# A change to a kernel

A Trainium2 kernel in Tile for eight cores. Each change is traced through the code before it is run; then its result is given, and at the end why.

## The inputs

From the reference program:

~~~python
D_MODEL = 1024
BATCH = 1
SEQ = 256
DEPTH = 2
CHUNK = 64
Q_BLOCK = 128
N_A_LAYERS = DEPTH // 2
N_B_LAYERS = DEPTH - N_A_LAYERS
DIFF_HEAD_DIM = 64
DIFF_V_DIM = 2 * DIFF_HEAD_DIM
DIFF_HEADS = D_MODEL // DIFF_V_DIM
DIFF_WIDTH = DIFF_HEADS * DIFF_V_DIM
MLA_NOPE_DIM = 128
MLA_ROPE_DIM = 64
MLA_V_DIM = 128
MLA_HEADS = D_MODEL // MLA_V_DIM
MLA_Q_RANK = 384
MLA_KV_RANK = 256
ROPE_BASE = 10000.0
N_EXPERTS = 32
N_GROUPS = 8
TOP_K = 2
EXPERT_FF = 256
NORM_EPS = 1e-5
DEEPNORM_ALPHA = (2 * DEPTH) ** 0.25
DEEPNORM_BETA = (8 * DEPTH) ** -0.25
kernel_name = 'hybrid_diffattn_mla_moe_deepnorm'
_drawn_inputs = setup_float32
def setup_float32(seed: int = 0) -> dict:
    key = jax.random.key(0)
    ks = jax.random.split(key, 19)
    d = D_MODEL
    def nrm(k, shape, scale):
        return jax.random.normal(k, shape, dtype=jnp.float32) * scale
    return {
        'x': nrm(ks[0], (BATCH, SEQ, d), 1.0),
        'diff_w_qkv': nrm(ks[1], (N_A_LAYERS, d, 3 * DIFF_WIDTH), d ** -0.5),
        'diff_lambda': nrm(ks[2], (N_A_LAYERS, 4, DIFF_HEAD_DIM), 0.1),
        'diff_subln_g': 1.0 + nrm(ks[3], (N_A_LAYERS, DIFF_V_DIM), 0.01),
        'diff_w_o': nrm(ks[4], (N_A_LAYERS, DIFF_WIDTH, d), DEEPNORM_BETA * DIFF_WIDTH ** -0.5),
        'mla_w_kv_a': nrm(ks[5], (d, MLA_KV_RANK + MLA_ROPE_DIM), d ** -0.5),
        'mla_kv_norm_g': 1.0 + nrm(ks[6], (MLA_KV_RANK,), 0.01),
        'mla_w_kv_b': nrm(ks[7], (MLA_KV_RANK, MLA_HEADS * (MLA_NOPE_DIM + MLA_V_DIM)), MLA_KV_RANK ** -0.5),
        'mla_w_q_a': nrm(ks[8], (N_B_LAYERS, d, MLA_Q_RANK), d ** -0.5),
        'mla_q_norm_g': 1.0 + nrm(ks[9], (N_B_LAYERS, MLA_Q_RANK), 0.01),
        'mla_w_q_b': nrm(ks[10], (N_B_LAYERS, MLA_Q_RANK, MLA_HEADS * (MLA_NOPE_DIM + MLA_ROPE_DIM)), MLA_Q_RANK ** -0.5),
        'mla_w_o': nrm(ks[11], (N_B_LAYERS, MLA_HEADS * MLA_V_DIM, d), DEEPNORM_BETA * (MLA_HEADS * MLA_V_DIM) ** -0.5),
        'router_w': nrm(ks[12], (d, N_EXPERTS), d ** -0.5),
        'router_b': nrm(ks[13], (N_EXPERTS,), 0.01),
        'moe_w_gate': nrm(ks[14], (DEPTH, N_EXPERTS, d, EXPERT_FF), d ** -0.5),
        'moe_w_up': nrm(ks[15], (DEPTH, N_EXPERTS, d, EXPERT_FF), d ** -0.5),
        'moe_w_down': nrm(ks[16], (DEPTH, N_EXPERTS, EXPERT_FF, d), DEEPNORM_BETA * EXPERT_FF ** -0.5),
        'ln_g': 1.0 + nrm(ks[17], (DEPTH, 2, d), 0.01),
        'ln_b': nrm(ks[18], (DEPTH, 2, d), 0.01),
    }
def setup_float32(seed=0):
    import zlib
    import numpy as np
    out = dict(_drawn_inputs(seed))
    spreads = {}
    factors = {'diff_subln_g': 8.0, 'mla_kv_norm_g': 8.0, 'mla_q_norm_g': 8.0}
    for name, (base, spread) in spreads.items():
        noise = np.random.default_rng([zlib.crc32(name.encode()), seed]).standard_normal(out[name].shape)
        drawn = base * np.exp(spread * noise) if base else spread * noise
        out[name] = jnp.asarray(drawn.astype(out[name].dtype))
    for name, factor in factors.items():
        out[name] = (out[name] * factor).astype(out[name].dtype)
    return out
def setup_inputs():
    return {k: jnp.asarray(v).astype(jnp.bfloat16) for k, v in setup_float32(0).items()}
~~~

## The kernel

This version passes the check below. Parts that the changes do not touch are left out, as marked.

~~~python
import math
import numpy as np
import ml_dtypes
import concourse.bass as bass
from concourse import mybir
F32 = mybir.dt.float32
BF = mybir.dt.bfloat16
F16 = mybir.dt.float16
U32 = mybir.dt.uint32
ACT = mybir.ActivationFunctionType
ALU = mybir.AluOpType
AX = mybir.AxisListType
EPS = 1e-5
ALPHA = 4.0 ** 0.25
LAM0 = 0.8 - 0.6 * math.exp(0.0)
QSCALE = 192.0 ** -0.5
GROUPS = [list(range(8))]
CAP = 64
RQ, RK = 0, 1
ISS = ((16, 99), (0, 0))
WN = (12, 12)
MB = 4
def input_shard_spec():
    c = ("core_a", "core_b", "hbm")
    return {
        "mla_w_kv_b": (None, c),
        "mla_w_q_b": (None, None, c),
        "moe_w_gate": (None, c, None, None),
        "moe_w_up": (None, c, None, None),
        "moe_w_down": (None, c, None, None),
    }
def _bias_table():
    q = np.arange(128)
    out = np.zeros((9, 128, 384), np.float32)
# ... lines 35 to 43 left out
    return out.astype(ml_dtypes.bfloat16)
def _rope_np():
    inv = 10000.0 ** (-np.arange(0, 64, 2, dtype=np.float64) / 64)
    ang = np.arange(256, dtype=np.float64)[None, :] * inv[:, None]
    c, s = np.cos(ang), np.sin(ang)
    return np.concatenate([c, c, -s, s], axis=0).astype(np.float32)
def kernel(tc, ins, outs):
# ... lines 51 to 59 left out
    with (
        tc.sbuf_pool(name="wts", bufs=1) as wp,
        tc.sbuf_pool(name="act", bufs=1) as ap,
        tc.sbuf_pool(name="work", bufs=1) as kp,
        tc.psum_pool(name="ps", bufs=1) as pp,
    ):
        def psB(shape=(128, 512), dtype=F32):
            return pp.tile(list(shape), dtype, name="psb", tag="B", bufs=7)
        def after(a, b, sync=True):
            kind = mybir.DependencyClass.Sync if sync else mybir.DependencyClass.NoSync
            why = mybir.DependencyReason.DATA if sync else mybir.DependencyReason.SCHED_ONLY
            tc.add_manual_dep(a.ins, b.ins.name, mybir.DependencyInfo(kind, why))
        def warm(n, dep, src=None):
            src = on512[:] if src is None else src
            w = pp.tile([128, 512], F32, name="warm", tag="W", bufs=1)
            f = src.shape[-1]
            for i in range(n):
                m = nc.tensor.matmul(w[:, 0:f], onesh[:], src, start=True, stop=True, skip_group_check=True)
                if i == 0 and dep is not None:
                    after(m, dep, dep.ins.engine != m.ins.engine)
            return m
        chain = []
        stream = []
        def issue(n=None, gate=None, window=4):
            for a in [stream.pop(0) for _ in range(len(stream) if n is None else min(n, len(stream)))]:
                d = nc.sync.dma_start(out=a[0], in_=a[1])
                if gate is not None:
                    after(d, gate)
                if len(a) == 2:
                    if len(chain) >= window:
                        after(d, chain[-window])
                    chain.append(d)
        onesh = wp.tile([128, 128], F16, name="onesh")
        nc.vector.memset(onesh[:], 1.0)
        onesb = wp.tile([128, 128], BF, name="onesb")
        nc.vector.memset(onesb[:], 1.0)
        ones1 = wp.tile([128, 128], F32, name="ones1")
        nc.vector.memset(ones1[:], 1.0)
        def eye(t, ones):
            nc.gpsimd.affine_select(
                out=t[:], in_=ones[:], pattern=[[1, 128]], compare_op=ALU.is_equal, fill=0.0, base=0, channel_multiplier=-1
            )
        idb = wp.tile([128, 128], BF, name="idb")
        eye(idb, onesb)
        xs = ap.tile([128, 2, 1024], BF, name="xs")
        xsrc = ins["x"][0].rearrange("(t p) d -> p t d", p=128)
        for t in range(2):
            nc.sync.dma_start(out=xs[:, t], in_=xsrc[:, t])
        wqkv = [wp.tile([128, 8, 128], BF, name=f"wqkv{j}") for j in range(3)]
        wsrc = ins["diff_w_qkv"][0].rearrange("(k p) f -> p k f", p=128)
        def load_qkv(j, c):
            nc.sync.dma_start(out=wqkv[j][:, c], in_=wsrc[:, c, bass.ds(pid_sp * 128 + j * 1024, 128)])
        load_qkv(0, slice(0, 8))
        load_qkv(1, slice(0, 4))
        load_qkv(1, slice(4, 8))
        bias0 = wp.tile([128, 384], BF, name="bias0")
        nc.sync.dma_start(out=bias0[:], in_=biasd[bass.ds(pid_sp, 1)].rearrange("o p f -> p (o f)"))
        lamt = wp.tile([128, 2, 2, 64], BF, name="lamt")
        nc.sync.dma_start(
            out=lamt[:].rearrange("p a b d -> p (a b d)"),
            in_=ins["diff_lambda"].rearrange("o a d -> (o a d)").partition_broadcast(128),
        )
        load_qkv(2, slice(0, 8))
        prow = wp.tile([96, 128], BF, name="prow")
        nc.vector.memset(prow[:], 0.0)
        lnr = wp.tile([32, 256], BF, name="lnr")
        wo = wp.tile([128, 8, 1024], BF, name="wo0", tag="wo")
        wosrc = ins["diff_w_o"][0].rearrange("(h p) d -> p h d", p=128)
        rwb = wp.tile([128, 8, 32], BF, name="rwb")
        rb = wp.tile([32, 32], BF, name="rb")
        xq = ap.tile([128, 256], BF, name="xq")
        wqa = wp.tile([128, 8, 384], BF, name="wqa")
        wkva = wp.tile([128, 8, 320], BF, name="wkva")
        csh = wp.tile([128, 32], F32, name="csh")
        c2 = wp.tile([128, 384], F32, name="c2")
        bias1 = wp.tile([128, 384], BF, name="bias1")
        wqb = wp.tile([128, 3, 192], BF, name="wqb")
        wkvb = wp.tile([128, 2, 256], BF, name="wkvb")
        moes = []
        def moe_stream(l):
            ws = [
                (
                    wp.tile([128, 8, 256], BF, name=f"wg{l}{e}", tag="wg", bufs=MB),
                    wp.tile([128, 8, 256], BF, name=f"wu{l}{e}", tag="wu", bufs=MB),
                    wp.tile([128, 2, 1024], BF, name=f"wd{l}{e}", tag="wd", bufs=MB),
                )
                for e in range(4)
            ]
            for e in range(4):
                for i, n in enumerate(("moe_w_gate", "moe_w_up")):
                    src = ins[n][l, e].rearrange("(c p) f -> p c f", p=128)
                    for j in (slice(0, 4), slice(4, 8)):
                        stream.append((ws[e][i][:, j], src[:, j]))
            for e in range(4):
                src = ins["moe_w_down"][l, e].rearrange("(j p) d -> p j d", p=128)
                for j in range(2):
                    stream.append((ws[e][2][:, j], src[:, j]))
            moes.append(ws)
        small = [
            (prow[64:65, :], ins["diff_subln_g"][:, :]),
            (prow[0:32, :], ins["ln_g"].rearrange("l i (c p) -> (l i c) p", p=128)),
            (prow[32:64, :], ins["ln_b"].rearrange("l i (c p) -> (l i c) p", p=128)),
            (prow[65:68, :], ins["mla_q_norm_g"][0].rearrange("(c p) -> c p", p=128)),
            (prow[68:70, :], ins["mla_kv_norm_g"].rearrange("(c p) -> c p", p=128)),
            (rwb[:], ins["router_w"].rearrange("(c p) e -> p c e", p=128)),
            (lnr[0:16, :], ins["ln_g"].rearrange("l i (q f) -> (l i q) f", q=4)),
            (lnr[16:32, :], ins["ln_b"].rearrange("l i (q f) -> (l i q) f", q=4)),
            (rb[:], ins["router_b"][:].partition_broadcast(32)),
        ]
        small += [(xq[32 * q : 32 * q + 32, :], ins["x"][0][bass.ds(pid_sp * 32, 32), q * 256 : q * 256 + 256]) for q in range(4)]
        for h in range(8):
            stream.append((wo[:, h], wosrc[:, h]))
            stream += [a + (0,) for a in small[h : h + 1]]
        n_wo = len(stream)
        moe_stream(0)
        for i, a in enumerate(small[8:]):
            stream.insert(n_wo + 2 * i + 1, a + (0,))
        for w, n in ((wqa, ins["mla_w_q_a"][0]), (wkva, ins["mla_w_kv_a"])):
            src = n.rearrange("(c p) f -> p c f", p=128)
            for j in (slice(0, 4), slice(4, 8)):
                stream.append((w[:, j], src[:, j]))
        stream += [
            (csh[:], cshd[bass.ds(pid_sp, 1)].rearrange("o p f -> p (o f)")),
            (wkvb[:], ins["mla_w_kv_b"].rearrange("(c p) f -> p c f", p=128)),
            (wqb[:], ins["mla_w_q_b"][0].rearrange("(c p) f -> p c f", p=128)),
            (bias1[:], biasd[8]),
            (c2[:], c2d[:, :]),
        ]
        issue(n_wo + 5)
        idf = wp.tile([128, 128], F32, name="idf")
        eye(idf, ones1)
        idh = wp.tile([128, 128], F16, name="idh")
        nc.gpsimd.tensor_copy(out=idh[:], in_=idb[:])
        esh = wp.tile([128, 2, 32], F16, name="esh")
        nc.vector.memset(esh[:], 0.0)
        blkf = wp.tile([128, 128], F32, name="blkf")
        pick = wp.tile([32, 8, 4, 32], BF, name="pick")
        pm1 = wp.tile([128, 2], F32, name="pm1")
        nc.vector.memset(pm1[:, 0:1], 1.0)
        nc.vector.memset(pm1[:, 1:2], -1.0)
        eps3 = wp.tile([128, 3], F32, name="eps3")
# ... lines 201 to 203 left out
        mhalf = wp.tile([128, 1], F32, name="mhalf")
        nc.vector.memset(mhalf[:], -0.5)
        nc.scalar.preload_act_table_set("exp_and_others")
        iota2 = wp.tile([128, 2 * CAP], F32, name="iota2")
        nc.gpsimd.iota(iota2[:], [[0, 2], [1, CAP]], base=0, channel_multiplier=0, allow_small_or_imprecise_dtypes=True)
        tri = wp.tile([128, 128], F16, name="tri")
# ... lines 210 to 216 left out
        on512 = wp.tile([128, 512], F16, name="on512")
        nc.gpsimd.memset(on512[:], 1.0)
        warm(24, None, onesh[:])
        i32 = wp.tile([32, 4, 32], BF, name="i32")
        nc.vector.tensor_copy(out=i32[:], in_=idb[0:32, 0:32].unsqueeze(1).to_broadcast([32, 4, 32]))
        i32f2 = wp.tile([32, 4, 32], F32, name="i32f2")
        nc.gpsimd.tensor_scalar(out=i32f2[:], in0=i32[:], scalar1=2.0, scalar2=None, op0=ALU.mult)
        i16 = wp.tile([16, 8, 16], BF, name="i16")
# ... lines 225 to 231 left out
        for h in range(2):
            nc.scalar.copy(out=esh[:, h, 16 * h : 16 * h + 16], in_=bps[:, 128:144])
        xT = ap.tile([128, 8, 256], BF, name="xT")
        for half in range(2):
# ... lines 236 to 240 left out
            nc.vector.tensor_copy(out=xT[:, half * 4 : half * 4 + 2], in_=pts[0][:])
            nc.scalar.copy(out=xT[:, half * 4 + 2 : half * 4 + 4], in_=pts[1][:])
        S = [psB((128, 256)) for _ in range(4)]
        KR = [(0, 128), (128, 384)]
# ... lines 245 to 252 left out
        qT = ap.tile([128, 256], F32, name="qT")
        kT = ap.tile([128, 256], F32, name="kT")
# ... lines 255 to 270 left out
        v0 = ap.tile([128, 2, 128], F32, name="v0")
        def bct(a, n=8):
            return a.unsqueeze(1).to_broadcast([128, n, 32])
        def bcc(a, n=8):
            return a.unsqueeze(2).to_broadcast([128, n, 32])
        def exchange(dst, src, **kw):
            with tc.collective(replica_groups=GROUPS, shared_outs=[dst], sems=1) as cc:
                (recv,) = cc.sems
                inc = cc.remote_dma_broadcast_einops(dst, src, remote_sem=recv, **kw)
                cc.wait_inc(recv, inc, acquire=[dst])
        ln_sq, ln_mm = [], []
        def ln_stats(st):
            mv = psB((128, 3))
            ln_mm[:] = [nc.tensor.matmul(mv[:], blkf[:], st[:], start=True, stop=True)]
            mvs = kp.tile([128, 3], F32, name="mvs")
            nc.vector.tensor_tensor(out=mvs[:], in0=mv[:], in1=eps3[:], op=ALU.add)
            var = kp.tile([128, 1], F32, name="var")
            nc.vector.scalar_tensor_tensor(
                out=var[:], in0=mvs[:, 0:1], scalar=mvs[:, 1:2], in1=mvs[:, 2:3], op0=ALU.mult, op1=ALU.add
            )
            rstd = kp.tile([128, 1], F32, name="rstd")
            nc.gpsimd.tensor_tensor(out=rstd[:], in0=var[:], in1=mhalf[:], op=ALU.pow)
            return mvs, rstd
        def ln_z(x, ps, rinv=None):
            st = kp.tile([128, 3], F32, name="st")
            z = kp.tile([128, 256], F32, name="z")
# ... lines 297 to 305 left out
            junk = kp.tile([128, 256], F32, name="junk")
            ln_sq[:] = [nc.scalar.activation(out=junk[:], in_=z[:], func=ACT.Square, accum_out=st[:, 2:3])]
            return z, st
        def ln_attn(x, ps, l, x1, x1h):
# ... lines 310 to 314 left out
            zT = kp.tile([128, 8, 32], F32, name="zT")
            nc.vector.tensor_copy(out=zT[:], in_=zTp[:])
            mvs, rstd = ln_stats(st)
            L = psB((32, 32))
            for i in range(8):
                nc.tensor.matmul(L[:], zT[:, i, :], grw[l][:, 2 * (i % 4) + i // 4, :], start=(i == 0), stop=(i == 7))
            zg = kp.tile([128, 256], F32, name="zg")
# ... lines 322 to 324 left out
            lg1 = kp.tile([32, 32], F32, name="lg1")
# ... lines 326 to 328 left out
            lg2 = kp.tile([32, 32], F32, name="lg2")
# ... lines 330 to 335 left out
            zs = kp.tile([128, 256], F32, name="zs")
# ... lines 337 to 340 left out
        def ln_moe(xa, f, l, dst):
            z, st = ln_z(xa, *f)
            mvs, rstd = ln_stats(st)
            zg = kp.tile([128, 256], F32, name="zg")
            nc.vector.scalar_tensor_tensor(
                out=zg[:], in0=z[:], scalar=mvs[:, 1:2], in1=gbt[:, 0, 2 * l + 1], op0=ALU.add, op1=ALU.mult
            )
            nc.vector.scalar_tensor_tensor(
                out=dst[:], in0=zg[:], scalar=rstd[:, 0:1], in1=gbt[:, 1, 2 * l + 1], op0=ALU.mult, op1=ALU.add
            )
        def out_proj(zq, w, lhs):
            first = None
            for n, (h, o) in enumerate(lhs):
                for q in range(4):
                    m = nc.tensor.matmul(
                        zq[32 * q : 32 * q + 32, :], o, w[:, h, q * 256 : q * 256 + 256],
                        start=(n == 0), stop=(n == len(lhs) - 1), skip_group_check=True,
                    )
                    first = first or m
            warm(1, m)
            return first
        def moe(l, lgt, x1h, weights, mid=None):
            xg = kp.tile([128, 8, 256], F16, name="xg")
            rr = kp.tile([128, 2, 8], F16, name="rr")
            rs = kp.tile([32, 8, 8], F16, name="rs")
            th = kp.tile([32, 8, 4], F32, name="rth")
            nc.scalar.activation(out=th[:].rearrange("p g e -> p (g e)"), in_=lgt[:], func=ACT.Tanh, scale=0.5)
            sel = kp.tile([32, 8, 4], F32, name="sel")
            nc.vector.scalar_tensor_tensor(out=sel[:], in0=th[:], scalar=0.5, in1=rbh[:], op0=ALU.mult, op1=ALU.add)
            hi = kp.tile([32, 8, 2], F32, name="rhi")
            pr = kp.tile([32, 8, 2], F32, name="rpr")
            lo = kp.tile([32, 8, 2], F32, name="rlo")
# ... lines 373 to 375 left out
            t1 = kp.tile([32, 8], F32, name="t1")
            nc.vector.tensor_tensor(out=t1[:], in0=hi[:, :, 0], in1=hi[:, :, 1], op=ALU.add)
            t2 = kp.tile([32, 8], F32, name="t2")
            nc.vector.tensor_tensor(out=t2[:], in0=pr[:, :, 0], in1=pr[:, :, 1], op=ALU.max)
            t3 = kp.tile([32, 8], F32, name="t3")
            nc.vector.tensor_tensor(out=t3[:], in0=hi[:, :, 0], in1=hi[:, :, 1], op=ALU.min)
            t4 = kp.tile([32, 8], F32, name="t4")
            nc.vector.tensor_tensor(out=t4[:], in0=lo[:, :, 0], in1=lo[:, :, 1], op=ALU.max)
            gs = kp.tile([32, 8], F32, name="gs")
            gsi = nc.vector.tensor_tensor(out=gs[:], in0=t1[:], in1=t2[:], op=ALU.max)
            sec = kp.tile([32, 8], F32, name="sec")
            nc.vector.tensor_tensor(out=sec[:], in0=t3[:], in1=t4[:], op=ALU.max)
            gm = kp.tile([32, 1], F32, name="gm")
            nc.vector.tensor_reduce(out=gm[:], in_=gs[:], axis=AX.X, op=ALU.max)
            pk = kp.tile([32, 8, 4], F32, name="pk")
# ... lines 391 to 393 left out
            ws = kp.tile([32, 8, 4], F32, name="ws")
            nc.vector.scalar_tensor_tensor(out=ws[:], in0=th[:], scalar=1.0, in1=pk[:], op0=ALU.add, op1=ALU.mult)
            ssum = kp.tile([32, 1], F32, name="ssum")
# ... lines 397 to 406 left out
            )
            issue(ISS[l][0], gsi)
            with tc.collective(replica_groups=GROUPS, shared_outs=[xg[:], rr[:]], sems=2) as cc:
                sx, sr = cc.sems
# ... lines 411 to 413 left out
                cc.wait_inc(sx, ix, acquire=[xg[:]])
            wl = warm(WN[l], ln_sq[1])
            if mid is not None:
                mid(rsi, wl)
# ... lines 418 to 423 left out
            rsm = nc.tensor.matmul(rsum[:], i32f2[:].rearrange("k q t -> k (q t)"), ssum[:], start=True, stop=True)
            after(rsm, g_rr, False)
            off = kp.tile([128, 2], F32, name="off")
            nc.vector.tensor_scalar(out=off[:], in0=rr[:, :, 4], scalar1=-1024.0, scalar2=1024.0, op0=ALU.mult, op1=ALU.add)
            ps_ = kp.tile([128, 2], F32, name="ps_")
            nc.vector.tensor_tensor(out=ps_[:], in0=off[:], in1=pos[:, 0:2], op=ALU.add)
            cnt = kp.tile([1, 1], mybir.dt.int32, name="cnt")
            fs = kp.tile([128, 2, 2, 2, 256], F16, name="fs")
            def one_pass(k):
                if k:
                    nc.vector.tensor_scalar(out=ps_[:], in0=ps_[:], scalar1=float(-CAP), scalar2=None, op0=ALU.add)
                pm = kp.tile([128, 2, 2 * CAP], F16, name="pm")
                for h in range(2):
                    nc.vector.tensor_scalar(out=pm[:, h], in0=iota2[:], scalar1=ps_[:, h : h + 1], scalar2=None, op0=ALU.is_equal)
                xc = kp.tile([128, 8, CAP], F16, name="xc")
                for half in range(2):
# ... lines 440 to 452 left out
                    else:
                        nc.scalar.copy(out=xc[:, 4:8], in_=xp[:])
                hs = kp.tile([128, 4, 2, CAP], F16, name="hs")
                for e in range(4):
                    wg, wu, wd = weights[e]
                    gp = psB((128, 2, CAP))
                    up = psB((128, 2, CAP))
# ... lines 460 to 465 left out
                    tt = kp.tile([128, 2, CAP], F32, name="tt", bufs=2)
                    nc.scalar.activation(out=tt[:], in_=gp[:], func=ACT.Tanh, scale=0.5)
                    if e == 0:
# ... lines 469 to 478 left out
                        wbs = kp.tile([128, 4, CAP], F32, name="wbs")
                        nc.scalar.copy(out=wbs[:], in_=wb[:])
                        pmt = psB((128, 2, 128), F16)
                        for h in range(2):
                            nc.tensor.transpose(pmt[:, h], pm[:, h], idh[:])
                        pt = kp.tile([128, 2, 128], F16, name="pt")
                        nc.scalar.copy(out=pt[:], in_=pmt[:])
                    sl = kp.tile([128, 2, CAP], F32, name="sl", bufs=2)
                    nc.vector.scalar_tensor_tensor(
                        out=sl[:], in0=tt[:], scalar=1.0, in1=gp[:], op0=ALU.add, op1=ALU.mult
                    )
                    sw = kp.tile([128, 2, CAP], F32, name="sw", bufs=2)
                    nc.vector.tensor_tensor(
                        out=sw[:], in0=sl[:], in1=wbs[:, e].unsqueeze(1).to_broadcast([128, 2, CAP]), op=ALU.mult
                    )
                    hs0 = nc.vector.tensor_tensor(out=hs[:, e], in0=sw[:], in1=up[:], op=ALU.mult)
                    if e == 0 and k == 0:
                        rinv = kp.tile([128, 1], F32, name="rinv")
                        after(nc.vector.reciprocal(out=rinv[:], in_=rsum[:]), hs0, False)
                        rinvs.append(rinv)
                        after(nc.vector.tensor_copy(out=cnt[:], in_=pos[0:1, 2:3]), hs0, False)
                ys = kp.tile([128, 512], F16, name="ys")
                yps = [psB((128, 256)) for _ in range(2)]
                for e, a in ((0, 0), (0, 1), (1, 0), (1, 1), (2, 0), (3, 0), (2, 1), (3, 1)):
                    for j in range(2):
                        for n in range(2):
                            nc.tensor.matmul(
                                yps[a][n * CAP : (n + 1) * CAP, :],
                                hs[:, e, j],
                                weights[e][2][:, j, n * 512 + a * 256 : n * 512 + a * 256 + 256],
                                start=(e == 0 and j == 0),
                                stop=(e == 3 and j == 1),
                                skip_group_check=True,
                            )
                nc.vector.tensor_copy(out=ys[:, 0:256], in_=yps[0][:])
                nc.scalar.copy(out=ys[:, 256:512], in_=yps[1][:])
                for a in range(2):
                    fp = [psB((128, 2, 256)) for _ in range(2)]
                    for h in range(2):
                        for n in range(2):
                            nc.tensor.matmul(
                                fp[n][:, h],
                                pt[n * CAP : (n + 1) * CAP, h, :],
                                ys[n * CAP : (n + 1) * CAP, a * 256 : a * 256 + 256],
                                start=True,
                                stop=True,
                            )
                    for n in range(2):
                        dst = fs[:, a, :, n]
                        if k:
                            nc.vector.tensor_tensor(out=dst, in0=dst, in1=fp[n][:], op=ALU.add)
                        elif n == 0:
                            nc.vector.tensor_copy(out=dst, in_=fp[n][:])
                        else:
                            last_fs.append(nc.scalar.copy(out=dst, in_=fp[n][:]))
            rinvs, last_fs = [], []
            one_pass(0)
            issue(ISS[l][1], last_fs[-1])
            nreg = nc.values_load(cnt[0:1, 0:1], min_val=0, max_val=256)
            with tc.If(nreg > CAP):
                with tc.For_i(1, 256 // CAP, 1):
                    one_pass(1)
            fr = kp.tile([128, 2, 2, 512], F16, name="fr")
            with tc.collective(replica_groups=GROUPS, shared_outs=[fr[:, a] for a in range(2)], sems=2) as cc:
                incs = []
                for a in range(2):
                    incs.append(
                        cc.remote_dma_broadcast_einops(
                            fr[:, a], fs[:, a].rearrange("p h n f -> p h (n f)"), remote_sem=cc.sems[a], rearrange="R (S t) h f -> S (R t) h f"
                        )
                    )
                for a in range(2):
                    cc.wait_inc(cc.sems[a], incs[a], acquire=[fr[:, a]])
            fsum = psB((128, 256))
            for a in range(2):
                for h in range(2):
                    for n in range(2):
                        q = 2 * n + a
                        nc.tensor.matmul(
                            fsum[32 * q : 32 * q + 32, :], esh[:, h], fr[:, a, h, n * 256 : n * 256 + 256], start=(h == 0), stop=(h == 1), skip_group_check=True
                        )
            return fsum, rinvs[0]
        lprod = ap.tile([128, 2, 64], F32, name="lprod")
        nc.gpsimd.tensor_tensor(out=lprod[:], in0=lamt[:, :, 0, :], in1=lamt[:, :, 1, :], op=ALU.mult)
        lsum = ap.tile([128, 2], F32, name="lsum")
        lsi = nc.vector.tensor_reduce(out=lsum[:], in_=lprod[:], axis=AX.X, op=ALU.add)
        after(lsi, kTi, False)
        lexp = ap.tile([128, 2], F32, name="lexp")
        after(nc.scalar.activation(out=lexp[:], in_=lsum[:], func=ACT.Exp), qTi, False)
        neglam = ap.tile([128, 1], F32, name="neglam")
        nc.vector.tensor_scalar(
            out=neglam[:], in0=lexp[:, 1:2], scalar1=lexp[:, 0:1], scalar2=-LAM0, op0=ALU.subtract, op1=ALU.add
        )
        nm = ap.tile([128, 4], F32, name="nm")
        sm = ap.tile([128, 4], F32, name="sm")
        P = ap.tile([128, 2, 384], F32, name="P")
        am = ap.tile([128, 384], F32, name="am")
        rt = ap.tile([128, 2], F32, name="rt")
        epsS = ap.tile([128, 2], F32, name="epsS")
        aT = ap.tile([128, 384], F32, name="aT")
        for t, (a, b) in enumerate(KR):
            for cp in range(2):
# ... lines 581 to 584 left out
                )
        nc.scalar.copy(out=v0[:], in_=vp[:])
        for t, (a, b) in enumerate(KR):
            nc.vector.reciprocal(out=rt[:, t : t + 1], in_=sm[:, 2 * t + 1 : 2 * t + 2])
# ... lines 589 to 598 left out
            for k in range(a, b, 128):
                nc.tensor.transpose(aTp[:, k - a : k - a + 128], am[:, k : k + 128], idf[:])
            nc.scalar.copy(out=aT[:, a:b], in_=aTp[:, 0 : b - a])
        par = wp.tile([128, 96], F32, name="par")
        ppar = psB((128, 96), BF)
        nc.tensor.transpose(ppar[:], prow[:], idb[0:96, 0:96])
        nc.vector.tensor_copy(out=par[:], in_=ppar[:])
        subg = wp.tile([128, 1], F32, name="subg")
        nc.vector.tensor_scalar(out=subg[:], in0=par[:, 64:65], scalar1=1.0 - LAM0, scalar2=None, op0=ALU.mult)
        oss = ap.tile([128, 2], F32, name="oss")
        orstd = ap.tile([128, 2], F32, name="orstd")
        on = ap.tile([128, 2, 128], F32, name="on")
        ojunk = ap.tile([128, 128], F32, name="ojunk")
        oTs = [psB((128, 128)) for _ in range(2)]
        ops = []
        for t in range(2):
# ... lines 615 to 619 left out
            pw = nc.gpsimd.tensor_tensor(out=orstd[:, t : t + 1], in0=oss[:, t : t + 1], in1=mhalf[:], op=ALU.pow)
            ops.append(op_)
        osends = []
        osend = ap.tile([128, 8, 2, 32], F16, name="osend")
        warm(2, pv)
        for t in range(2):
            nc.vector.tensor_scalar(out=on[:, t], in0=ops[t][:], scalar1=orstd[:, t : t + 1], scalar2=None, op0=ALU.mult)
            tr = nc.tensor.transpose(oTs[t][:], on[:, t], idf[:])
            r = slice(4 * t, 4 * t + 4)
            oT3 = oTs[t][:].rearrange("p (s t) -> p s t", s=4)
            os_i = nc.vector.tensor_scalar(out=osend[:, r, 0, :], in0=oT3, scalar1=subg[:, 0:1], scalar2=None, op0=ALU.mult)
            oslo = nc.vector.scalar_tensor_tensor(
                out=osend[:, r, 1, :], in0=oT3, scalar=subg[:, 0:1], in1=osend[:, r, 0, :], op0=ALU.mult, op1=ALU.subtract
            )
            warm(2 if t == 0 else 4, tr)
            osends.append(os_i)
        issue(16, osends[0])
        orecv = ap.tile([128, 8, 64], F16, name="orecv")
        exchange(orecv[:], osend[:].rearrange("p s h t -> p s (h t)"), rearrange="R p S f -> S p R f")
        gbt = wp.tile([128, 2, 4, 256], BF, name="gbt")
        for l in range(2):
            for a in range(2):
                gp_ = psB((128, 2, 256))
                for i in range(2):
                    gm_ = nc.tensor.matmul(
                        gp_[:, i], pick[:, a * 4 + l * 2 + i].rearrange("k q t -> k (q t)"), lnr[:], start=True, stop=True
                    )
                    if l == 0 and a == 0 and i == 0:
                        after(gm_, tr, False)
                nc.scalar.copy(out=gbt[:, a, 2 * l : 2 * l + 2], in_=gp_[:])
        rbh = wp.tile([32, 8, 4], F32, name="rbh")
        nc.gpsimd.tensor_scalar(
# ... lines 652 to 654 left out
        def router_tables(l, pool_dep, dve_dep, pe_dep=None):
            gw = wp.tile([128, 8, 32], F32, name=f"grw{l}")
            gwi = nc.gpsimd.tensor_tensor(out=gw[:], in0=rwb[:], in1=bcc(par[:, l * 16 : l * 16 + 8]), op=ALU.mult)
            after(gwi, pool_dep, False)
            bw = kp.tile([128, 8, 32], F32, name="brw")
            bwi = nc.gpsimd.tensor_tensor(out=bw[:], in0=rwb[:], in1=bcc(par[:, 32 + l * 16 : 32 + l * 16 + 8]), op=ALU.mult)
            after(bwi, gwi, False)
            gbs = kp.tile([128, 2, 32], F32, name="gbs")
            for a, w in enumerate((gw, bw)):
                gri = nc.vector.tensor_reduce(out=gbs[:, a], in_=w[:].rearrange("p c e -> p e c"), axis=AX.X, op=ALU.add)
                after(gri, dve_dep, False)
            rows = psB((32, 64))
            rm = nc.tensor.matmul(rows[:], ones1[:, 0:32], gbs[:].rearrange("p a e -> p (a e)"), start=True, stop=True)
            if pe_dep is not None:
                after(rm, pe_dep, False)
            rw_s = wp.tile([32, 2, 32], F32, name=f"rows{l}")
            nc.vector.tensor_copy(out=rw_s[:].rearrange("p a e -> p (a e)"), in_=rows[:])
            grw.append(gw)
            grow.append(rw_s[:, 0])
            brow.append(rw_s[:, 1])
        router_tables(0, pw, oslo)
        hps = psB((128, 256))
        first = out_proj(hps, wo, [(h, orecv[:, h, i * 32 : i * 32 + 32]) for h in range(8) for i in range(2)])
        (moe0,) = moes
        x1 = ap.tile([128, 256], F32, name="x1")
        x1h = ap.tile([128, 256], F16, name="x1h")
        lg0 = ln_attn(xq, hps, 0, x1, x1h)
        xa0 = ap.tile([128, 256], F32, name="xa0")
# ... lines 683 to 686 left out
        wo1 = wp.tile([128, 8, 1024], BF, name="wo1", tag="wo")
        wosrc1 = ins["mla_w_o"][0].rearrange("(h p) d -> p h d", p=128)
        stream += [(wo1[:, h], wosrc1[:, h]) for h in range(8)]
        moe_stream(1)
        issue(8 + 4)
        moe1 = moes[1]
        x2 = ap.tile([128, 256], F32, name="x2")
        ln_moe(xa0, f0, 0, x2)
        wkr = wp.tile([128, 8, 128], BF, name="wkr")
        wqr = wp.tile([128, 3, 128], BF, name="wqr")
        def rotate(dst, src, o, dep):
            for a, b, n in ((0, o, 64), (64, o + 32, 32), (96, o, 32)):
                after(nc.scalar.copy(out=dst[:, :, a : a + n], in_=src[:, :, b : b + n]), dep, False)
        rotate(wkr, wkva, 256, ln_sq[0])
        warm(4, ln_mm[0])
        x2T = psB((128, 256))
        for j in range(2):
            xt2 = nc.tensor.transpose(x2T[:, j * 128 : (j + 1) * 128], x2[:, j * 128 : (j + 1) * 128], idf[:])
        x2T3 = x2T[:].rearrange("p (i t) -> p i t", i=8)
        x2s = ap.tile([128, 8, 2, 32], F16, name="x2s")
        t_sq = nc.scalar.copy(out=x2s[:, :, 0, :], in_=x2T3)
        nc.vector.tensor_tensor(out=x2s[:, :, 1, :], in0=x2T3, in1=x2s[:, :, 0, :], op=ALU.subtract)
        pre = nc.scalar.preload_act_table_set("sqrt_and_others")
        after(pre, t_sq, False)
        rotate(wqr, wqb, 128, pre)
        warm(2, xt2)
        lat = psB((128, 6, 64))
        stat = [wqa[:, :, i * 128 : (i + 1) * 128] for i in range(3)]
        stat += [wkva[:, :, i * 128 : (i + 1) * 128] for i in range(2)] + [wkr[:]]
        for i in range(6):
            for ci in range(8):
                c = 2 * (ci % 4) + ci // 4
                lat_m = nc.tensor.matmul(
                    lat[:, i, :], stat[i][:, c, :], x2s[:, ci].rearrange("p h t -> p (h t)"), start=(ci == 0), stop=(ci == 7)
                )
        lraw = ap.tile([128, 6, 32], F32, name="lraw")
        nc.vector.tensor_reduce(out=lraw[:], in_=lat[:].rearrange("p i (h t) -> p i t h", h=2), axis=AX.X, op=ALU.add)
        lnk = ap.tile([128, 2, 32], F32, name="lnk")
        lnq = ap.tile([128, 3, 32], F32, name="lnq")
        lk = ap.tile([128, 128], F16, name="lk")
        lq = ap.tile([128, 192], F16, name="lq")
        lr = ap.tile([128, 96], F32, name="lr")
        for ln, lx, n, c in ((lnk, lk, 2, 3), (lnq, lq, 3, 0)):
            l4 = lx[:].rearrange("p (c h t) -> p c h t", c=n, h=2)
            nc.vector.tensor_tensor(out=ln[:], in0=lraw[:, c : c + n], in1=bcc(par[:, 65 + c : 65 + c + n], n), op=ALU.mult)
            nc.vector.tensor_copy(out=l4[:, :, 0, :], in_=ln[:])
            g3 = nc.vector.tensor_tensor(out=l4[:, :, 1, :], in0=ln[:], in1=l4[:, :, 0, :], op=ALU.subtract)
        lsq = ap.tile([128, 5, 32], F32, name="lsq")
        nc.scalar.activation(out=lsq[:, 0:3], in_=lraw[:, 0:3], func=ACT.Square, scale=384.0 ** -0.5)
        nc.scalar.activation(out=lsq[:, 3:5], in_=lraw[:, 3:5], func=ACT.Square, scale=256.0 ** -0.5)
        kcs = ap.tile([128, 32], F32, name="kcs")
        nc.gpsimd.tensor_tensor(out=kcs[:], in0=lraw[:, 5], in1=csh[:], op=ALU.mult)
        warm(3, lat_m)
        lms = psB((128, 64))
        for c in range(5):
            lmi = nc.tensor.matmul(
                lms[:, 32 * (c >= 3) : 32 * (c >= 3) + 32], ones1[:], lsq[:, c], start=(c in (0, 3)), stop=(c in (2, 4))
            )
        krp = psB((128, 32))
        krm = nc.tensor.matmul(krp[:], ssf, kcs[:], start=True, stop=True)
        after(krm, lmi, False)
        t_rt = nc.scalar.activation(out=lr[:, 32:96], in_=lms[:], func=ACT.Sqrt, bias=epst)
        after(t_rt, pre, False)
        t_kr = nc.scalar.copy(out=lr[:, 0:32], in_=krp[:])
        after(t_kr, t_rt, False)
        pre2 = nc.scalar.preload_act_table_set("exp_and_others")
        after(pre2, t_kr, False)
        lrr = nc.vector.reciprocal(out=lr[:, 32:96], in_=lr[:, 32:96])
        S1 = [psB((128, 256)) for _ in range(2)]
        for t, (a, b) in enumerate(KR):
            b1m = nc.tensor.matmul(S1[t][:, 0 : b - a], idb[:], bias1[:, a:b], start=True, stop=False, skip_group_check=True)
            after(b1m, krm, False)
        warm(7, b1m)
        gk = ap.tile([128, 8, 128], F16, name="gk")
        gq = ap.tile([128, 8, 192], F16, name="gq")
        gr = ap.tile([128, 8, 96], F32, name="gr")
        def u32(t):
            return t[:].rearrange("p r f -> p (r f)").bitcast(U32).rearrange("p (r f) -> p r f", r=8)
        issue(12, lrr)
        with tc.collective(replica_groups=GROUPS, shared_outs=[u32(gk), u32(gq), u32(gr)], sems=3) as cc:
            incs = [
                cc.remote_dma_broadcast_einops(u32(g_), l_[:].bitcast(U32), remote_sem=cc.sems[i], repeat="R p f -> S p R f")
                for i, (g_, l_) in enumerate(((gk, lk), (gq, lq), (gr, lr)))
            ]
            for i, g_ in enumerate((gk, gq, gr)):
                cc.wait_inc(cc.sems[i], incs[i], acquire=[u32(g_)])
        def lat_in(ch, part):
            if ch >= 3:
                o = (ch - 3) * 64 + part * 32
                return gk[:, :, o : o + 32]
            o = ch * 64 + part * 32
            return gq[:, :, o : o + 32]
        kp1 = psB((128, 256))
        n = 0
        for ch in range(2):
            for part in range(2):
                m = nc.tensor.matmul(kp1[:], wkvb[:, ch, 0:128], lat_in(3 + ch, part), start=(n == 0), stop=(n == 3))
                n += 1
        qps1 = []
        for w in (wqb[:, :, 0:128], wqr[:]):
            n = 0
            qp = psB((128, 256))
            for ch in range(3):
                for part in range(2):
                    nc.tensor.matmul(qp[:], w[:, ch, :], lat_in(ch, part), start=(n == 0), stop=(n == 5))
                    n += 1
            qps1.append(qp)
        q1 = ap.tile([128, 256], F32, name="q1")
        q1i = nc.scalar.mul(out=q1[:], in_=qps1[0][:], mul=QSCALE)
        qr = ap.tile([128, 256], F32, name="qr")
        qri = nc.vector.tensor_tensor(out=qr[:], in0=qps1[1][:], in1=csq, op=ALU.mult)
        ckc = ap.tile([128, 2, 8, 32], F16, name="ckc")
        for ch in range(2):
            nc.gpsimd.tensor_copy(out=ckc[:, ch], in_=lat_in(3 + ch, 0))
        k1 = ap.tile([128, 256], F32, name="k1")
        k1i = nc.vector.tensor_tensor(
            out=k1[:].rearrange("p (r t) -> p r t", r=8), in0=kp1[:].rearrange("p (r t) -> p r t", r=8), in1=gr[:, :, 64:96], op=ALU.mult
        )
        after(k1i, qri, False)
        rcp = psB((128, 4))
        for r in range(8):
# ... lines 808 to 813 left out
        rc = ap.tile([128, 4], F32, name="rc")
        rci = nc.vector.tensor_copy(out=rc[:], in_=rcp[:])
        after(rci, k1i, False)
        for t, (a, b) in enumerate(KR):
            q = slice(t * 128, (t + 1) * 128)
            nc.tensor.matmul(S1[t][:, 0 : b - a], qr[:, q], gr[:, 0 : 4 * t + 4, 0:32], start=False, stop=False, skip_group_check=True)
        for t, (a, b) in enumerate(KR):
            q = slice(t * 128, (t + 1) * 128)
            s1m = nc.tensor.matmul(S1[t][:, 0 : b - a], q1[:, q], k1[:, 0 : b - a], start=False, stop=True, skip_group_check=True)
        vp1 = psB((128, 2, 128))
# ... lines 824 to 828 left out
        v1 = ap.tile([128, 2, 128], F16, name="v1")
        nm1 = ap.tile([128, 2], F32, name="nm1")
        sm1 = ap.tile([128, 2], F32, name="sm1")
        P1 = ap.tile([128, 384], F32, name="P1")
        p1 = ap.tile([128, 384], F16, name="p1")
        pT = ap.tile([128, 384], F16, name="pT")
        for t, (a, b) in enumerate(KR):
# ... lines 836 to 839 left out
            )
            after(e_, pre2, False)
        for t in range(2):
            nc.scalar.mul(out=v1[:, t], in_=vp1[:, t], mul=rc[:, t + 2 * RK : t + 2 * RK + 1])
        for t, (a, b) in enumerate(KR):
# ... lines 845 to 847 left out
            for k in range(a, b, 128):
                nc.tensor.transpose(pTp[:, k - a : k - a + 128], p1[:, k : k + 128], idh[:])
            nc.scalar.copy(out=pT[:, a:b], in_=pTp[:, 0 : b - a])
        oT1 = psB((128, 256))
        nc.tensor.matmul(oT1[:], v1[:, 0, :], pT[:, 0:256], start=True, stop=False, skip_group_check=True)
        pv1 = nc.tensor.matmul(oT1[:, 128:256], v1[:, 1, :], pT[:, 256:384], start=False, stop=True, skip_group_check=True)
        os1 = ap.tile([128, 8, 32], F16, name="os1")
        g4 = nc.vector.tensor_copy(out=os1[:].rearrange("p s t -> p (s t)"), in_=oT1[:])
        or1 = ap.tile([128, 8, 32], F16, name="or1")
        issue(None, g4)
        exchange(or1[:], os1[:], rearrange="R p S f -> S p R f")
        warm(2, pv1)
        hp1 = psB((128, 256))
        out_proj(hp1, wo1, [(h, or1[:, h, :]) for h in range(8)])
        x3 = ap.tile([128, 256], F32, name="x3")
        x3h = ap.tile([128, 256], F16, name="x3h")
        lg1_ = ln_attn(x2, hp1, 1, x3, x3h)
        xa1 = ap.tile([128, 256], F32, name="xa1")
        nc.gpsimd.tensor_scalar(out=xa1[:], in0=x3[:], scalar1=ALPHA, scalar2=None, op0=ALU.mult)
        f1 = moe(1, lg1_, x3h, moe1)
        x4 = ap.tile([128, 256], BF, name="x4")
        ln_moe(xa1, f1, 1, x4)
        og = ap.tile([128, 8, 256], BF, name="og")
        with tc.collective(replica_groups=GROUPS, shared_outs=[og[32 * i : 32 * i + 32] for i in range(4)], sems=4) as cc:
            incs = []
            for i in range(4):
                r = slice(i * 32, i * 32 + 32)
                incs.append(cc.remote_dma_broadcast_einops(og[r], x4[r, :], remote_sem=cc.sems[i], repeat="R p f -> S p R f"))
            for i in range(4):
                cc.wait_inc(cc.sems[i], incs[i], acquire=[og[i * 32 : i * 32 + 32]])
# ... lines 878 to 884 left out
~~~

## The check

Each version is built for the chip and then run in the instruction-level simulator with its race detector on. The run must end, and the outputs must be finite and agree with the reference within bounds. A version can fail by a data race, a semaphore race, a deadlock, NaN or inf, wrong values, a read of memory that it has not written, or a refusal by the build. The simulator fills memory that was never written with NaN and refuses most reads of bytes that still belong to an earlier tile. Tile gives a tile its slot at its first write; tiles of one tag take their slots in the order in which the code first writes them, while other ready work may be reordered; a deadlock over slots is found when the kernel is built.

## Change 1, to the kernel above

~~~diff
--- before.py
+++ after.py
@@ -16,8 +16,9 @@
 QSCALE = 192.0 ** -0.5
 GROUPS = [list(range(8))]
 CAP = 64
+LO, LA = 15, 24 + 4 - 3 - 15 + 2 + 2
 RQ, RK = 0, 1
-ISS = ((16, 99), (0, 0))
+ISS = ((LA, 99), (0, 0))
 WN = (12, 12)
 MB = 4
 def input_shard_spec():
@@ -88,6 +89,8 @@
                 if len(a) == 2:
                     if len(chain) >= window:
                         after(d, chain[-window])
+                    if chain:
+                        after(d, chain[-1], False)
                     chain.append(d)
         onesh = wp.tile([128, 128], F16, name="onesh")
         nc.vector.memset(onesh[:], 1.0)
@@ -141,7 +144,7 @@
                 (
                     wp.tile([128, 8, 256], BF, name=f"wg{l}{e}", tag="wg", bufs=MB),
                     wp.tile([128, 8, 256], BF, name=f"wu{l}{e}", tag="wu", bufs=MB),
-                    wp.tile([128, 2, 1024], BF, name=f"wd{l}{e}", tag="wd", bufs=MB),
+                    wp.tile([128, 2, 2, 2, 256], BF, name=f"wd{l}{e}", tag="wd", bufs=MB),
                 )
                 for e in range(4)
             ]
@@ -150,10 +153,11 @@
                     src = ins[n][l, e].rearrange("(c p) f -> p c f", p=128)
                     for j in (slice(0, 4), slice(4, 8)):
                         stream.append((ws[e][i][:, j], src[:, j]))
-            for e in range(4):
-                src = ins["moe_w_down"][l, e].rearrange("(j p) d -> p j d", p=128)
-                for j in range(2):
-                    stream.append((ws[e][2][:, j], src[:, j]))
+            for a in range(2):
+                for e in range(4):
+                    src = ins["moe_w_down"][l, e].rearrange("(j p) (n a f) -> p a j n f", p=128, n=2, a=2)
+                    for j in range(2):
+                        stream.append((ws[e][2][:, a, j], src[:, a, j]))
             moes.append(ws)
         small = [
             (prow[64:65, :], ins["diff_subln_g"][:, :]),
@@ -499,20 +503,18 @@
                         after(nc.vector.tensor_copy(out=cnt[:], in_=pos[0:1, 2:3]), hs0, False)
                 ys = kp.tile([128, 512], F16, name="ys")
                 yps = [psB((128, 256)) for _ in range(2)]
-                for e, a in ((0, 0), (0, 1), (1, 0), (1, 1), (2, 0), (3, 0), (2, 1), (3, 1)):
+                def down(e, a):
                     for j in range(2):
                         for n in range(2):
                             nc.tensor.matmul(
                                 yps[a][n * CAP : (n + 1) * CAP, :],
                                 hs[:, e, j],
-                                weights[e][2][:, j, n * 512 + a * 256 : n * 512 + a * 256 + 256],
+                                weights[e][2][:, a, j, n],
                                 start=(e == 0 and j == 0),
                                 stop=(e == 3 and j == 1),
                                 skip_group_check=True,
                             )
-                nc.vector.tensor_copy(out=ys[:, 0:256], in_=yps[0][:])
-                nc.scalar.copy(out=ys[:, 256:512], in_=yps[1][:])
-                for a in range(2):
+                def scatter(a):
                     fp = [psB((128, 2, 256)) for _ in range(2)]
                     for h in range(2):
                         for n in range(2):
@@ -531,9 +533,18 @@
                             nc.vector.tensor_copy(out=dst, in_=fp[n][:])
                         else:
                             last_fs.append(nc.scalar.copy(out=dst, in_=fp[n][:]))
+                for e, a in ((0, 0), (1, 0), (2, 0), (0, 1), (3, 0)):
+                    down(e, a)
+                nc.vector.tensor_copy(out=ys[:, 0:256], in_=yps[0][:])
+                down(1, 1)
+                down(2, 1)
+                scatter(0)
+                down(3, 1)
+                last_fs.append(nc.vector.tensor_copy(out=ys[:, 256:512], in_=yps[1][:]))
+                scatter(1)
             rinvs, last_fs = [], []
             one_pass(0)
-            issue(ISS[l][1], last_fs[-1])
+            issue(ISS[l][1], last_fs[1])
             nreg = nc.values_load(cnt[0:1, 0:1], min_val=0, max_val=256)
             with tc.If(nreg > CAP):
                 with tc.For_i(1, 256 // CAP, 1):
@@ -633,7 +644,7 @@
             )
             warm(2 if t == 0 else 4, tr)
             osends.append(os_i)
-        issue(16, osends[0])
+        issue(LO, osends[0])
         orecv = ap.tile([128, 8, 64], F16, name="orecv")
         exchange(orecv[:], osend[:].rearrange("p s h t -> p s (h t)"), rearrange="R p S f -> S p R f")
         gbt = wp.tile([128, 2, 4, 256], BF, name="gbt")
@@ -728,7 +739,9 @@
         lr = ap.tile([128, 96], F32, name="lr")
         for ln, lx, n, c in ((lnk, lk, 2, 3), (lnq, lq, 3, 0)):
             l4 = lx[:].rearrange("p (c h t) -> p c h t", c=n, h=2)
-            nc.vector.tensor_tensor(out=ln[:], in0=lraw[:, c : c + n], in1=bcc(par[:, 65 + c : 65 + c + n], n), op=ALU.mult)
+            lni = nc.vector.tensor_tensor(out=ln[:], in0=lraw[:, c : c + n], in1=bcc(par[:, 65 + c : 65 + c + n], n), op=ALU.mult)
+            if c == 0:
+                after(lni, g3, False)
             nc.vector.tensor_copy(out=l4[:, :, 0, :], in_=ln[:])
             g3 = nc.vector.tensor_tensor(out=l4[:, :, 1, :], in0=ln[:], in1=l4[:, :, 0, :], op=ALU.subtract)
         lsq = ap.tile([128, 5, 32], F32, name="lsq")
@@ -736,7 +749,7 @@
         nc.scalar.activation(out=lsq[:, 3:5], in_=lraw[:, 3:5], func=ACT.Square, scale=256.0 ** -0.5)
         kcs = ap.tile([128, 32], F32, name="kcs")
         nc.gpsimd.tensor_tensor(out=kcs[:], in0=lraw[:, 5], in1=csh[:], op=ALU.mult)
-        warm(3, lat_m)
+        warm(4, lat_m)
         lms = psB((128, 64))
         for c in range(5):
             lmi = nc.tensor.matmul(
@@ -756,7 +769,7 @@
         for t, (a, b) in enumerate(KR):
             b1m = nc.tensor.matmul(S1[t][:, 0 : b - a], idb[:], bias1[:, a:b], start=True, stop=False, skip_group_check=True)
             after(b1m, krm, False)
-        warm(7, b1m)
+        warm(1, b1m)
         gk = ap.tile([128, 8, 128], F16, name="gk")
         gq = ap.tile([128, 8, 192], F16, name="gq")
         gr = ap.tile([128, 8, 96], F32, name="gr")
@@ -782,6 +795,7 @@
             for part in range(2):
                 m = nc.tensor.matmul(kp1[:], wkvb[:, ch, 0:128], lat_in(3 + ch, part), start=(n == 0), stop=(n == 3))
                 n += 1
+        warm(2, m)
         qps1 = []
         for w in (wqb[:, :, 0:128], wqr[:]):
             n = 0
~~~

### Trace

Step 1. The hunks, in order.
- Constants: `LO, LA = 15, 24 + 4 - 3 - 15 + 2 + 2`, so LA = 14; `ISS` goes from 16 to LA for layer 0.
- `issue`: a NoSync edge from each chained DMA to `chain[-1]`.
- `wd` tiles: [128, 2, 1024] becomes [128, 2, 2, 2, 256], tag "wd", 4 slots, still 4096 bytes per partition.
- `moe_stream`: the down weights are streamed by a, e, j.
- `one_pass`: `down` and `scatter` helpers, a new order, and the second `ys` copy on VectorE and in `last_fs`.
- The layer gate becomes `last_fs[1]`.
- `issue(16, osends[0])` becomes `issue(LO, ...)`.
- `lni` gains an edge to `g3`; warm counts go 3 to 4 and 7 to 1; a new `warm(2, m)` appears.

Step 2. The NoSync edge. Does it close a cycle? `chain` is appended in program order, and each edge points from a later SP DMA to an earlier one. Gates (`osends[0]`, `gsi`, `last_fs[1]`, `lrr`, `g4`) are printed before the DMAs that they hold. At the first DMA `if chain:` is false. Layer-1 pieces wait for layer-0 slots whose readers all stand earlier in the program. No edge points forward, so there is no cycle here.

Step 3. The layout of `wd`. The source is [256, 1024] with columns split as `(n a f)`, so f = 256 and column = n*512 + a*256 + f. `src[:, a, j]` is [128, 2, 256], and `ws[e][2][:, a, j]` is [128, 2, 256]. The reader takes `weights[e][2][:, a, j, n]`, columns n*512 + a*256 onwards, which are exactly those of the removed slice. The mapping is right wherever the piece has been loaded.

Step 4. How many pieces does the stream hold now? The `wo` loop gives 8 weights and `small[0:8]`, so n_wo = 16 (indices 0 to 15). Gate and up give 4 × 2 × 2 = 16 entries. Down formerly gave 4 × 2 = 8 and now gives 2 × 4 × 2 = 16. `small` has 9 + 4 = 13 entries, so 5 are inserted at 17, 19, 21, 23 and 25. Gate and up therefore sit at 16, 18, 20, 22, 24 and 26 to 36. Down sits at 37 to 52: a = 0 at 37 to 44, a = 1 at 45 to 52. Then come wqa 53, 54; wkva 55, 56; csh 57; wkvb 58; wqb 59; bias1 60; c2 61. The total is 62, where it was 54.

Step 5. What is popped, and when? `issue(n_wo + 5)` pops 21: 0 to 20. `issue(LO, osends[0])` pops 15: 21 to 35. `issue(ISS[l][0], gsi)` pops 14: 36 to 49. That makes 50, while down ends at index 52. In the old code 21 + 16 + 16 = 53 of 54 were popped, past the then last down index 44. Now three down pieces stay in the list: 50 = (a 1, e 2, j 1), 51 = (a 1, e 3, j 0) and 52 = (a 1, e 3, j 1).

Step 6. Are those three issued before a reader? The next printed pop is `issue(ISS[l][1], last_fs[1])` with 99, and it stands after `one_pass(0)`. Inside `one_pass(0)`, `down(2, 1)` with j = 1 reads `weights[2][2][:, 1, 1, n]`, and `down(3, 1)` reads `weights[3][2][:, 1, 0, n]` and `[:, 1, 1, n]`. At those points no DMA has been traced to these bytes. Some lines of `moe` and `one_pass` are left out and are not guessed at; on the printed lines nobody else pops the stream.

Step 7. Could dependency tracking still hold the matmuls back? Dependencies come from the access history, in trace order. A read traced before the write becomes a write-after-read edge: the DMA waits for the matmul. The gate adds a further wait, since `last_fs[1]` is the `ys[:, 256:512]` copy, which itself follows `down(3, 1)`. So every schedule runs these matmuls first. There is no deadlock, because the reads wait for nothing; they simply find unwritten bytes. Layer 0 is the first user of the four "wd" slots, so those bytes, 1024 per missing piece, were never written. The tiles do have slots, from their a = 0 pieces.

Step 8. Is `last_fs[1]` the element meant? In `one_pass(0)`, `scatter(0)` appends its n = 1 copy at index 0, the `ys` copy is index 1, and `scatter(1)` gives index 2. The index exists.

Step 9. PSUM in the new order. First writes on tag "B" come as yps[0], yps[1], fp, fp, then two more fp. At `scatter(0)` yps[1] is open and two fp tiles are live, three of seven slots. yps[1] keeps its own bank, so no `start=True` of `scatter(0)` clears its bits. `scatter(0)` reads only ys columns 0 to 255, which are written before it. The second copy goes PSUM to SBUF on VectorE with one input, which is legal.

Step 10. The other small edits. In the `ln` loop the first trip has c = 3 and sets `g3`; the second has c = 0 and uses it, so the name exists. `warm(2, m)` uses `m` from the kp1 loop and the "W" bank, apart from kp1's own bank. The later uses of wqa, wkva, csh, wkvb, wqb, bias1 and c2 that are printed stand after the pop of 99, so their postponement closes at that line.

Step 11. Weighing. One fault is found, and it is certain on every schedule: three quarter-tiles of layer 0's down weights are read by TensorE before any write. The read itself comes before the NaN that it would bring into `yps[1]`. The forecast is a failure by a read of memory never written.

Verdict before the run: it reads memory that it has not written, or goes out of bounds (chance of passing: 4 in 100).

### Result

The version read memory that it had not written, or went out of bounds.

~~~text
concourse.bass_interp.WorkerFailure: Worker process crashed during simulation: 1 (exit code 1), 2 (exit code 1), 3 (exit code 1), 4 (exit code 1), 5 (exit code 1), 6 (exit code 1), 7 (exit code 1), 8 (exit code 1)
Worker 1 raised RuntimeError: Attempt to read data for sbuf tensor wd02_152 (id: 37) accessed memory that's uninitialized
(The other workers' errors are in this exception's `raised`, and on stderr.)
~~~

## Trying a fix

Steps 5 and 6 found this fault: `wd02` in the message is layer 0's expert 2, whose unissued piece 50 `down(2, 1)` reads first. LO = 15 and LA = 14 together, with the down weights split, set it off. The pops before `one_pass(0)` must reach piece 52: 53 - 21 - 15 = 17.

~~~diff
--- before.py
+++ after.py
@@ -17,5 +17,5 @@
 GROUPS = [list(range(8))]
 CAP = 64
-LO, LA = 15, 24 + 4 - 3 - 15 + 2 + 2
+LO, LA = 15, 24 + 4 - 3 - 15 + 2 + 2 + 3
 RQ, RK = 0, 1
 ISS = ((LA, 99), (0, 0))
~~~

With LA = 17 the pops are 21 + 15 + 17 = 53, so pieces 50 to 52 are traced before `down` reads them and the matmuls wait for them. The other nine pieces follow at the pop of 99, before their printed readers. Layer 1's 40 pieces are all popped by `issue(None, g4)`. No slot or bank is added. The remaining risk is a reader of `wqa` to `bias1` in left-out lines, or a fault after the stopped run's first read. Chance of passing: 91 in 100.

The patched version passed the check.

The passing run confirms that 53 pops before `one_pass(0)` suffice and that no fault that the check sees hid behind the first read; the patched version was not run on a chip. The patch cures the fault: the three pieces now get a DMA before their readers, and the matmuls wait for it. It gives up only the lower count of 14 behind `gsi`; the finer pieces and the new order stay. Raising `LO` from 15 to 18 would also bring the total to 53, but no run tried it.

## Why change 1 failed

The rule comes from the code and the message: a read traced before the DMA does not wait for it, and the simulator refuses these matmuls' read of unwritten bytes. Before the change, 53 pops reached far past the last down weight at 44, so every down DMA was traced before its readers. After the split the same 53 pops would just have reached the last piece at 52, but the lowered counts stopped at 49. A chip would be harmed too: by the code the matmuls run before the weights land and multiply whatever SBUF holds.

The trace in hindsight. Steps 4 to 7 decided it, and their counts hold when recounted: 62 entries, 50 popped, 1024 bytes per missing piece, and the old 53 of 54. Step 6 set aside the left-out lines of `moe` and `one_pass`; the failing run settles that no unseen line loads the first missing piece before its read. That run ended there and left open the parts of steps 9 and 10 that only the simulator checks. The patched version passed with the new PSUM order and the small edits in place, which agrees with both steps, though no run tested those hunks alone.

To carry over. When a change adds or splits entries of a list that is issued by fixed counts, reorders them or lowers a count, add up the pops against the index of the last entry needed before each reader. A DMA traced after the read cannot supply it.
